# FFNs, three-branch attention mixing and two modulated mixer layers, fp32

A Trainium2 kernel in raw Bass, and a series of changes to it. Each change is traced through the code, then its result is given.

Weights stream from HBM as slabs into a ring of four SBUF slots, and TensorE multiplies them group by group into PSUM. The product of group g lies in the bank that `acc(g)` gives, bank 0 for even g and bank 2 for odd g (FFN groups also use the bank after it), and `slab_done` counts the slabs that TensorE has consumed. ScalarE and VectorE read the bank, and VectorE raises `evacuated` by one per group, which TensorE awaits before it writes the same bank two groups later. In the projection groups ScalarE squares a bank for the per-head norm, and VectorE copies out values and scales queries and keys. Many other orderings go through `Signal` objects: `kernel` builds the program once to number every `mark` and a second time so that `after` can wait for that number.

## The inputs

The reference program's inputs, by name, type and shape:

~~~text
x: float32 [1, 256, 2048]
ffn1_norm: float32 [1, 2048]
ffn1_w_gu: float32 [1, 2048, 11264]
ffn1_w_down: float32 [1, 5632, 2048]
mix_norm: float32 [1, 2048]
w_in: float32 [1, 2048, 10788]
qk_gain: float32 [1, 3, 2, 64]
sinks: float32 [1, 8]
cmp_pos: float32 [1, 2, 32, 64]
cmp_w1: float32 [1, 2, 2048, 256]
cmp_w2: float32 [1, 2, 256, 64]
w_branch_a: float32 [1, 256, 2048]
w_branch_b: float32 [1, 512, 2048]
w_branch_c: float32 [1, 768, 2048]
w_out: float32 [1, 2048, 2048]
ffn2_norm: float32 [1, 2048]
ffn2_w_gu: float32 [1, 2048, 11264]
ffn2_w_down: float32 [1, 5632, 2048]
c_2: float32 [1, 2048]
norm_g_2: float32 [2, 2048]
w_ada_2: float32 [2, 2048, 6144]
b_ada_2: float32 [2, 6144]
w_in_2: float32 [2, 2048, 6656]
w_fft_2: float32 [2, 512, 512]
na_rel_bias_2: float32 [2, 8, 15, 31]
ret_logit_fwd_2: float32 [2, 8]
ret_logit_bwd_2: float32 [2, 8]
conv_w_2: float32 [2, 31, 512]
conv_b_2: float32 [2, 512]
conv_ln_g_2: float32 [2, 512]
conv_ln_b_2: float32 [2, 512]
conv_w_pw_2: float32 [2, 512, 512]
w_out_2: float32 [2, 2048, 2048]
final_g_2: float32 [2048]
~~~

## The kernel

This version passes the check below. Parts that the changes do not touch are left out, as marked.

~~~python
from contextlib import ExitStack
from math import prod
import numpy as np
import concourse.bass as bass
from concourse import mybir
F32 = mybir.dt.float32
ALU = mybir.AluOpType
ACT = mybir.ActivationFunctionType
AXX = mybir.AxisListType.X
P = 128
S = 256
TT = S // P
D = 2048
DC = D // P
FF = 5632
FC = FF // P
DH = 64
EPS = 1e-6
W2 = 2 * P
HALF = 8
DOWN = 11
RING = 4
SLOT = DOWN * W2
NCMP, CMP_STRIDE, CMP_END = 15, 16, 31
TAPS = 31
GU_GROUPS, DOWN_GROUPS = FF // W2, D // W2
FFN_SLABS, FFN_GROUPS = 4 * GU_GROUPS + 4 * DOWN_GROUPS, GU_GROUPS + DOWN_GROUPS
PROJ, GATES, BRANCH, OUTG = 18, 24, 24, 8
MIX_SLABS = 2 * PROJ + 2 + 4 + 2 * GATES + 14 + 2 * OUTG
MIX_GROUPS = PROJ + 1 + GATES + BRANCH + OUTG
PIECE = 26
LAY_SLABS, LAY_GROUPS = 2 * PIECE + 2 + 2 * OUTG, PIECE + 4 + OUTG
S_F1, S_MIX = 0, FFN_SLABS
S_F2 = S_MIX + MIX_SLABS
S_LAY = [S_F2 + FFN_SLABS, S_F2 + FFN_SLABS + LAY_SLABS]
G_LOAD = 8
G_F1, G_MIX = G_LOAD, G_LOAD + FFN_GROUPS
G_F2 = G_MIX + MIX_GROUPS
G_LAY = [G_F2 + FFN_GROUPS, G_F2 + FFN_GROUPS + LAY_GROUPS]
G_END = G_LAY[1] + LAY_GROUPS
X_READY = [G_F1, G_MIX, G_F2, G_LAY[0], G_LAY[1], G_END]
NORMED = {0: (0, 2, 0), 1: (2, 2, 0), 2: (4, 2, 0), 3: (6, 2, 1), 4: (8, 2, 1), 5: (10, 2, 1),
          9: (12, 2, 2), 10: (14, 2, 2), 11: (16, 1, 3), 12: (17, 2, 4), 13: (19, 2, 4), 14: (21, 2, 4),
          16: (23, 1, 5), 17: (24, 1, 5)}
VALUES = {6: (0, 2), 7: (2, 2), 8: (4, 2), 11: (6, 1), 16: (7, 1), 17: (8, 1)}
CMP_GROUP = 15
A_COLS, B_Q, C_Q, C_KV = 2304, 2304, 3072, 3840
CGATE0, GATE0 = 4608, 4644
NEG = 1e33
def slopes(n):
    return [float(v) for v in np.float32(2.0) ** (np.float32(-8.0) * np.arange(1, n + 1, dtype=np.float32) / np.float32(n))]
SL_A, SL_B, SL_C = slopes(12), slopes(8), slopes(12)
# ... lines 53 to 59 left out
CONST_COLS = _at
PIECES = (2, 3, 4, 10, 11, 6, 7, 8, 0, 1, 5, 9, 12)
BASE_END, MIX_END = CONST["eps"][1], CONST["cmask"][1]
def constant_table():
    c = np.zeros((P, CONST_COLS), np.float32)
    def put(name, value):
        a, b = CONST[name]
        c[:value.shape[0], a:b] = value
    p = np.arange(P)
    put("ident", np.eye(P))
    put("ones", np.ones((P, P)))
    put("blocks", (p[:, None] // DH == p[None, :] // DH).astype(float))
    put("eps", np.full((P, 1), EPS))
    t = np.arange(S)
    d = t[:, None] - t[None, :]
    def tiles(keep, dist=d):
        m = np.where(keep, dist, NEG)
        return np.concatenate([m[:P, :P], m[P:, :]], axis=1)
    put("dist", np.concatenate([tiles((d >= 0) & (d <= 128)), tiles((d >= 0) & (d % 4 == 0)),
                                tiles((d >= 0) & (d % 16 == 0)), tiles((d >= 0) & (d <= 127)),
                                tiles(d >= 0)], axis=1))
    dc = t[:, None] - (CMP_STRIDE * np.arange(NCMP) + CMP_END)[None, :]
    put("cdist", np.concatenate([np.where(dc >= 0, dc, NEG)[:P], np.where(dc >= 0, dc, NEG)[P:]], 1))
    put("cmask", np.concatenate([(dc >= 0)[:P], (dc >= 0)[P:]], 1).astype(float))
    half = DH // 2
    inv = np.float32(10000.0) ** (-np.arange(half, dtype=np.float32) / np.float32(half))
    ang = (t.astype(np.float32)[:, None] * inv[None, :]).astype(np.float64)
    put("cos", np.cos(ang).T[p % half])
    put("sin", np.sin(ang).T[p % half])
    rot = np.zeros((P, P))
    for m in range(P):
        first = m % DH < half
        rot[m + half if first else m - half, m] = -1.0 if first else 1.0
    put("rot", rot)
    dts = (t[None, :] - t[:, None]).astype(float)
    put("dpos", np.concatenate([np.maximum(dts, 0)[:P], np.maximum(dts, 0)[P:]], 1))
    put("dneg", np.concatenate([np.maximum(-dts, 0)[:P], np.maximum(-dts, 0)[P:]], 1))
    a = 2 * np.pi * np.outer(p, p) / P
    put("dft", np.concatenate([np.cos(a), np.sin(a)], 1))
    a = 2 * np.pi * (np.outer(t, t) % S) / S
    n = 1 / np.sqrt(S * P)
    put("dcos", np.concatenate([n * np.cos(a)[:P], n * np.cos(a)[P:]], 1))
    put("dsin", np.concatenate([-n * np.sin(a)[:P], -n * np.sin(a)[P:]], 1))
    strip = np.zeros((62, 191))
    for r in range(2):
        for j in range(31):
            strip[31 * r + j, 78 - j + DH * r] = 1.0
    put("strip", strip)
    col = p % DH
    start = np.clip(col - 8, 0, DH - 16)
    kc = np.arange(DH)
    put("wmask", np.where((kc[None] >= start[:, None]) & (kc[None] < start[:, None] + 16), 0.0, -1e30))
    return c
PARAM_TILES = [
# ... lines 114 to 123 left out
PARAMS = _at
ADA_RING = FC * S
SILU = ADA_RING + 2 * DC * W2
ADA_ACC = SILU + 2 * 512
QK, VN = 0, 25 * S
GT = VN + TT * 9 * P
SQ, LN, RS, VRAW = GT, GT + 1024, GT + 2048, GT + 3072
CRAW, CBLK, CHID = GT + 4096, GT + 4608, GT + 5568
CTMP = CHID + 4 * 2 * NCMP
OT = GT + 48 * S
EB = OT + 12 * S
PT = EB + 2 * 1280
DIST = PT + 9 * P
UN = DIST + (CONST_COLS - MIX_END) + 96
RB = DIST + (CONST_COLS - MIX_END)
LQ, LV = 0, 16 * S
FX = LV + 2 * TT * 4 * P
LG = FX + 4 * S
CT = LG + 16 * S
UPAD = CT + 16 * S
UW = S + TAPS - 1
CY = UPAD + 4 * UW
NB = CY + 4 * S
LSQ = NB + 48 * DH
LT1, LT2 = LSQ + 1024, LSQ + 2048
assert LT2 + 1024 <= EB
class Signal:
    def __init__(self, handle, marks, final):
        self.handle, self.marks, self.final, self.n = handle, marks, final, 0
    def mark(self, *key):
        key = key[0] if len(key) == 1 else key
        self.n += 1
        self.marks[key] = self.n
        return self.handle, 1
    def after(self, *key):
        key = key[0] if len(key) == 1 else key
        return self.handle, self.marks[key] if self.final else 1
def build(nc, a, out, const, marks, final):
    ctx = ExitStack()
    with ctx:
        def sb(name, shape):
            return ctx.enter_context(nc.sbuf_tensor(name, shape, F32))
        def sem(name):
            return ctx.enter_context(nc.semaphore(name))
        def signal(name):
            return Signal(sem(name), marks.setdefault(name, {}), final)
# ... lines 170 to 172 left out
        U = sb("U", [P, UN])
# ... lines 174 to 191 left out
        ps = ctx.enter_context(nc.psum_tensor("ps", [P, 8, 512], F32))
        def u(start, *shape):
            v = U[0:shape[0], start:start + prod(shape[1:])]
            if len(shape) == 3:
                v = v.rearrange("p (a b) -> p a b", a=shape[1])
            if len(shape) == 4:
                v = v.rearrange("p (a b c) -> p a b c", a=shape[1], b=shape[2])
            return v
        def cst(name, rows=P):
            lo, hi = CONST[name]
            if hi <= BASE_END:
                return base[0:rows, lo:hi]
            at = DIST + lo - (BASE_END if hi <= MIX_END else MIX_END)
            return U[0:rows, at:at + hi - lo]
        def pcol(name, j=0, n=1):
            return par[:, PCOL[name] + j:PCOL[name] + j + n]
# ... lines 208 to 235 left out
        def rows(w, chunk0, n):
            return w.rearrange("(c p) n -> p c n", p=P)[:, chunk0:chunk0 + n, :]
        def slot_view(n, chunks, cols):
            return ring[:, n % RING, 0:chunks * cols].rearrange("p (c w) -> p c w", c=chunks)
        def halves(w, col, cols=W2):
            for k in range(2):
                n = len(slabs)
                slabs.append([(slot_view(n, HALF, cols), rows(w, k * HALF, HALF)[:, :, col:col + cols])])
        def paired_heads(w, col, per, j0):
            for k in range(2):
                n = len(slabs)
                view = slot_view(n, HALF, W2)
                src = rows(w, k * HALF, HALF)[:, :, col:col + 2 * per * DH].rearrange("p c (g j d) -> p c g j d", g=2, j=per)
                slabs.append([(view[:, :, (2 * j + g) * DH:(2 * j + g + 1) * DH], src[:, :, g, j0 + j, :])
                              for j in range(2) for g in range(2)])
        def stream():
# ... lines 252 to 268 left out
            for k in range(2):
                n = len(slabs)
                slabs.append([(slot_view(n, 2, 1024), rows(a["w_branch_a"][0], 0, 2)[:, :, k * 1024:(k + 1) * 1024])])
            for w, per, cols in ((a["w_branch_b"][0], 4, 512), (a["w_branch_c"][0], 6, 256)):
                src = w.rearrange("(g j d) n -> g d j n", g=2, j=per)
                for k in range(D // cols):
                    n = len(slabs)
                    v = slot_view(n, per, cols)
                    slabs.append([(v[g * DH:(g + 1) * DH], src[g][:, :, k * cols:(k + 1) * cols]) for g in range(2)])
# ... lines 278 to 283 left out
            for l in range(2):
# ... lines 285 to 287 left out
                for w in (a["w_fft_2"][l], a["conv_w_pw_2"][l]):
                    n = len(slabs)
                    slabs.append([(slot_view(n, 4, 512), rows(w, 0, 4))])
                for p in range(OUTG):
                    halves(a["w_out_2"][l], p * W2)
        def down_slabs(w):
            for g in range(DOWN_GROUPS):
                for k in range(4):
                    n = len(slabs)
                    slabs.append([(slot_view(n, DOWN, W2), rows(w, k * DOWN, DOWN)[:, :, g * W2:(g + 1) * W2])])
        stream()
        assert len(slabs) == S_LAY[1] + LAY_SLABS
        loaded, _count = [], [0] * RING
        for n, parts in enumerate(slabs):
            _count[n % RING] += 16 * len(parts)
            loaded.append(_count[n % RING])
        def slab_loaded(n, more=0):
            return slab_in[n % RING], loaded[n] + more
        def acc(g, side=0):
            return ps[:, 2 * (g % 2) + side, :]
        def pt_bank(i):
            return ps[:, 1 if i < 4 else 7, (i % 4) * P:(i % 4 + 1) * P] if i < 8 else ps[:, 3, S:S + P]
        dist = cst("dist").rearrange("p (t c) -> p t c", t=5)
        def dist_of(table, T):
            return dist[:, table, 0:P] if T == 0 else dist[:, table, P:P + S]
        def segment(T, bank, col, n, q, k, half, **more):
            return dict(T=T, bank=bank, col=col, n=n, q=q, k=k, half=half, **more)
        def block_of(T, col, n, val):
            return dict(T=T, col=col, n=n, v=val)
        def finish(units, name):
            for i, un in enumerate(units):
                un["key"] = (*name, i)
                un["prev"] = units[i - 1]["key"] if i else None
                un["prev2"] = units[i - 2]["key"] if i > 1 else None
                un["e"] = i % 2
                for T in range(TT):
                    mine = [b for b in un["blocks"] if b["T"] == T]
                    for b in mine:
                        b["first"], b["last"] = b is mine[0], b is mine[-1]
            return units
        def units_mix():
            units = []
# ... lines 330 to 348 left out
            for hh in range(12):
# ... lines 350 to 363 left out
                units.append(dict(segs=segs, blocks=blks + cmps, half=g, out=oT[:, 6 + j, :], gate=hh, softmax=soft))
            return finish(units, ("mix",))
        def units_na(l):
            units = []
            for hh in range(8):
# ... lines 369 to 373 left out
                units.append(dict(segs=segs, blocks=blks, half=half, out=cT[:, 4 + c, :],
                                  softmax=[dict(col=0, n=S), dict(col=512, n=S)]))
            return finish(units, ("na", l))
        def units_ret(l):
            units = []
            for hh in range(8):
                half, c = hh % 2, hh // 2
                vcols = slice(half * DH, half * DH + DH)
                segs = [segment(st, 4 + st, 0, S, lq[:, 12 + c, :], lq[:, 8 + c, :], half) for st in range(TT)]
                units.append(dict(segs=segs, blocks=[], half=half, head=hh, out=cT[:, 8 + c, :],
                                  v=[lv[:, TT + st, c, vcols] for st in range(TT)],
                                  before=("ret", l, hh - 1) if hh else ("na", l, 7)))
            return finish(units, ("ret", l))
        rowbuf = u(4096, P, 5, P)
        def param_rows(t, r0, src):
            n, w = src.shape
            return rowbuf[r0:r0 + n, t, 0:w], src
        by_rows = lambda ap: ap.rearrange("(r c) -> r c", c=P)
        PAR_LOADS = [param_rows(0, 0, by_rows(a["ffn1_norm"][0])), param_rows(0, 16, by_rows(a["mix_norm"][0])),
# ... lines 393 to 402 left out
        N_PAR = len(PAR_LOADS)
        SMALL, LATE = 16 * 7, 16 * 33
        block = ctx.enter_context(nc.Block())
        @block.sync
        def _(sp):
            for T in range(TT):
                sp.dma_start(u(0, P, TT, D)[:, T, :], a["x"][0, T * P:(T + 1) * P, :]).then_inc(x_in, 16)
            def load(n):
                if n >= RING:
                    sp.wait_ge(slab_done, n - RING + 1)
                for dst, src in slabs[n]:
                    sp.dma_start(dst, src).then_inc(slab_in[n % RING], 16)
            def load_ffn(w_gu, w_down, s0):
                for n in range(s0, s0 + 8):
                    load(n)
                with sp.Fori(1, GU_GROUPS // 2) as i:
                    for k in range(8):
                        n = s0 + k
# ... lines 421 to 425 left out
                s1 = s0 + 4 * GU_GROUPS
                with sp.Fori(0, DOWN_GROUPS // 2) as i:
                    for k in range(8):
                        n = s1 + k
# ... lines 430 to 444 left out
        def _(pool):
            for l in range(2):
                w = a["w_ada_2"][l].rearrange("(c p) n -> p c n", p=P)
                slot = [u(ADA_RING + k * DC * W2, P, DC, W2) for k in range(2)]
                if l == 1:
                    pool.wait_ge(evacuated, G_F2)
                    pool.dma_start(U[:, DIST:DIST + CONST_COLS - MIX_END], const[:, MIX_END:CONST_COLS]).then_inc(late_in, 16)
                    for ll in range(2):
                        for r in range(2):
                            src = a["na_rel_bias_2"][ll, :, 5 - r:11 - r, :].rearrange("h d j -> j h d")
                            dst = u(RB, P, 2, 8, 6)[31 * r:31 * r + 31, ll]
                            for hh in range(8):
                                pool.dma_start(dst[:, hh, :], src[:, hh, :], allow_slow_non_contiguous=True).then_inc(late_in, 16)
                for k in range(2):
                    pool.dma_start(slot[k], w[:, :, k * W2:(k + 1) * W2]).then_inc(ada_in[k], 16)
                with pool.Fori(0, 11) as i:
                    for k in range(2):
                        pool.wait_ge(ada_sum, i * 2 + (24 * l + 1 + k))
                        pool.dma_start(slot[k], w[:, :, bass.ds(i * (2 * W2) + (k + 2) * W2, W2)]).then_inc(ada_in[k], 16)
        @block.tensor
        def _(pe):
            mm = nc.tensor.matmul
            def transpose(dst, src):
                n = src.shape[0]
                return nc.tensor.transpose(dst, src, ident[0:n, 0:n])
            def halves_product(g, n, moving, cols=W2):
                pe.wait_ge(evacuated, g - 1)
# ... lines 472 to 481 left out
            def norm_sum(r):
                for c in range(DC):
                    if c % HALF == 0:
                        pe.wait_ge(*sq_ready.after(r, c // HALF))
                    last = mm(ps[:, 5, 0:S], ones, u(0, P, DC, S)[:, c, :], start=c == 0, stop=c == DC - 1)
                last.then_inc(*sumsq.mark(r))
            def ffn(f, s0, g0, r):
                norm_sum(r)
                pe.wait_ge(*h_ready.after(r))
                with pe.Fori(0, GU_GROUPS // 2) as i:
                    for k in range(2):
                        pe.wait_ge(evacuated, i * 2 + (g0 + k - 1))
# ... lines 494 to 506 left out
                pe.wait_ge(evacuated, g1)
                with pe.Fori(0, DOWN_GROUPS // 2) as i:
                    for k in range(2):
                        pe.wait_ge(evacuated, i * 2 + (g1 + k - 1))
# ... lines 511 to 520 left out
                        for b in range(3):
                            for c in range(2):
                                last = mm(ps[:, 4, bass.ds(i * 12 + (6 * k + 2 * b + c), 1)],
                                          u(ADA_ACC, P, 6, W2)[:, 3 * k + b, c * P:(c + 1) * P], ones[:, 0:1],
                                          start=True, stop=True)
                        last.then_inc(ada_red, 1)
            pe.wait_ge(const_in, 32)
            pe.wait_ge(par_in, 16 * N_PAR)
            for t, tile in enumerate(PARAM_TILES):
                n = sum(w for _, w in tile)
                transpose(ps[:, 4 + t // 4, (t % 4) * P:(t % 4) * P + n], u(4096, P, 5, P)[0:n, t, :]).then_inc(*pt_done.mark(t))
            pe.wait_ge(x_in, 32)
            for g in range(G_LOAD):
# ... lines 534 to 543 left out
            def proj_lag(p):
                if p in NORMED:
                    n = NORMED[p][1]
                    pe.wait_ge(*act_out.after("psq", p))
                    if p > 0:
                        pe.wait_ge(*act_out.after("pln", max(q for q in NORMED if q < p)))
                    mm(ps[:, 5, 0:n * S], blocks, u(SQ + (p % 2) * 512, P, n * S), start=True, stop=True).then_inc(*pe_out.mark("pstat", p))
                if p in VALUES:
                    n = VALUES[p][1]
# ... lines 553 to 595 left out
            pe.wait_ge(*act_out.after("kcsq"))
            mm(ps[:, 5, 0:NCMP], blocks, kcs[:, 0, :], start=True, stop=True).then_inc(*pe_out.mark("kcstat"))
            def scores_of(un):
                key, segs = un["key"], un["segs"]
                if un["prev"] is not None:
                    pe.wait_ge(*biased.after(un["prev"]))
                for seg in segs:
                    rows_ = slice(seg["half"] * DH, seg["half"] * DH + DH)
                    last = mm(ps[:, seg["bank"], seg["col"]:seg["col"] + seg["n"]],
                              seg["q"][rows_, seg["T"] * P:(seg["T"] + 1) * P], seg["k"][rows_, 0:seg["n"]],
                              start=True, stop=True)
                last.then_inc(*scores.mark(key))
            def transposes_of(un):
                pe.wait_ge(*probs.after(un["key"]))
                if un["prev"] is not None:
                    pe.wait_ge(*ptc.after(un["prev"]))
                    pe.wait_ge(*o_out.after(un["prev"]))
                for i, b in enumerate(un["blocks"]):
                    last = transpose(pt_bank(i)[0:b["n"], :], ebuf[:, un["e"], b["col"]:b["col"] + b["n"]])
                last.then_inc(*ptr.mark(un["key"]))
            def values_of(un):
                pe.wait_ge(*ptc.after(un["key"]))
                for i, b in sorted(enumerate(un["blocks"]), key=lambda ib: ib[1]["T"]):
                    last = mm(ps[un["half"] * DH:(un["half"] + 1) * DH, 3, b["T"] * P:(b["T"] + 1) * P],
                              b["v"], pT[0:b["n"], i * P:(i + 1) * P], start=b["first"], stop=b["last"])
                last.then_inc(*pv.mark(un["key"]))
            def decayed_values(un):
                pe.wait_ge(*biased.after(un["key"]))
                pe.wait_ge(*o_out.after(un["before"]))
                r0, hh = un["half"] * DH, un["head"]
                for st in range(TT):
                    last = mm(ps[r0:r0 + DH, 3, 0:S], un["v"][st], ebuf[:, hh % 2, st * S:(st + 1) * S],
                              start=st == 0, stop=st == TT - 1)
                last.then_inc(*pv.mark(un["key"]))
# ... lines 630 to 633 left out
            pe.wait_ge(*act_out.after("gn"))
            for step in range(len(first) + 1):
                if step < len(first):
                    scores_of(first[step])
                if step > 0:
# ... lines 639 to 665 left out
            for l in range(2):
# ... lines 667 to 671 left out
                for b in range(8):
# ... lines 673 to 676 left out
                    for k in range(8):
                        at = 63 - (8 * b + k)
                        last = mm(ps[:, 6 + b % 2, k * 48:(k + 1) * 48], strip[:, at:at + P],
                                  rbl, start=True, stop=True)
                    last.then_inc(*pe_out.mark("nb", l, b))
                norm_sum(3 + l)
                pe.wait_ge(*h_ready.after(3 + l))
                def lay_lag(p):
                    if p in (10, 11, 12, 13):
                        pe.wait_ge(evacuated, g0 + p + 1)
                        if p > 10:
                            pe.wait_ge(*vec_out.after("rotp", l, p - 1))
                        mm(ps[:, 6, :], cst("rot"), u(LQ + (8 + 2 * (p - 10)) * S, P, 512), start=True, stop=True
                           ).then_inc(*pe_out.mark("rot", l, p))
                    if p in (4, 5, 14, 15):
# ... lines 692 to 722 left out
                for c in range(4):
# ... lines 724 to 727 left out
                    for T in range(TT):
                        last = mm(ps[:, 6, T * S:(T + 1) * S], fx[:, c, T * P:(T + 1) * P], cst("dft"), start=True, stop=True)
                    last.then_inc(*pe_out.mark("fp", l, c))
                    pe.wait_ge(*vec_out.after("fp", l, c))
# ... lines 732 to 739 left out
                for c in range(2):
                    pe.wait_ge(*act_out.after("rsq", l, c))
                    mm(ps[:, 5, :], blocks, u(LSQ + 512 * c, P, 512), start=True, stop=True).then_inc(*pe_out.mark("rstat", l, c))
                    pe.wait_ge(*act_out.after("rrs", l, c))
                pe.wait_ge(*vec_out.after("tap", l, 3, TAPS - 1))
# ... lines 745 to 779 left out
        def _(act):
            fn = nc.scalar.activation
            def chained(ins, *key):
                ins.then_inc(*act_out.mark(*key))
                act.wait_ge(*act_out.after(*key))
# ... lines 785 to 794 left out
            def norm_act(r):
                act.wait_ge(evacuated, X_READY[r])
                for k in range(2):
                    fn(u(0, P, DC, S)[:, k * HALF:(k + 1) * HALF, :], x[:, k * HALF:(k + 1) * HALF, :], ACT.Square
                       ).then_inc(*sq_ready.mark(r, k))
                act.wait_ge(*sumsq.after(r))
                if r > 0:
                    act.wait_ge(*h_ready.after(r - 1))
                chained(fn(lnx[:, :], ps[:, 5, 0:S], ACT.Ln, bias=eps, scale=1.0 / D), "ln", r)
                fn(rstd[:, :], lnx[:, :], ACT.Exp, scale=-0.5).then_inc(*rstd_ready.mark(r))
            def ffn_act(f, s0, g0, r):
                norm_act(r)
                with act.Fori(0, GU_GROUPS // 2) as i:
                    for k in range(2):
                        act.wait_ge(slab_done, i * 8 + (s0 + 4 * k + 2))
                        act.wait_ge(evacuated, i * 2 + (g0 + k - 1))
                        fn(u(SILU + 512 * k, P, 512), acc(g0 + k, 0), ACT.Silu).then_inc(silu_done, 1)
# ... lines 812 to 820 left out
            for p in range(PROJ + 1):
                if p < PROJ and p in NORMED:
                    n = NORMED[p][1]
                    act.wait_ge(slab_done, S_MIX + 2 * p + 2)
                    back = [q for q in NORMED if q < p and (q - p) % 2 == 0]
                    if back:
                        act.wait_ge(*pe_out.after("pstat", back[-1]))
                    fn(u(SQ + (p % 2) * 512, P, n * S), acc(G_MIX + p)[:, 0:n * S], ACT.Square).then_inc(*act_out.mark("psq", p))
                q = p - 1
                if q in NORMED:
                    n = NORMED[q][1]
                    act.wait_ge(*pe_out.after("pstat", q))
                    back = [r for r in NORMED if r < q and (r - q) % 2 == 0]
                    chained(fn(u(LN + (q % 2) * 512, P, n * S), ps[:, 5, 0:n * S], ACT.Ln, bias=eps, scale=1.0 / DH), "pln", q)
                    if back:
# ... lines 836 to 856 left out
            def exps(un):
                act.wait_ge(*biased.after(un["key"]))
                for i, sm in enumerate(un["softmax"]):
                    last = fn(ebuf[:, un["e"], sm["col"]:sm["col"] + sm["n"]], ebuf[:, un["e"], sm["col"]:sm["col"] + sm["n"]],
                              ACT.Exp, bias=negmax[:, un["e"], i:i + 1], accum_out=den[:, un["e"], i:i + 1])
                last.then_inc(*expd.mark(un["key"]))
            def pt_copies(un):
# ... lines 864 to 871 left out
                if full > 8:
                    last = fn(pT[:, 8 * P:9 * P], ps[:, 3, S:S + P], ACT.Copy)
                if full < len(un["blocks"]):
                    k = len(un["blocks"]) - full
                    last = fn(pT[0:NCMP, full * P:(full + k) * P], ps[0:NCMP, 7, (full - 4) * P:(full - 4 + k) * P], ACT.Copy)
                last.then_inc(*ptc.mark(un["key"]))
            first = units_mix()
            act.wait_ge(*vec_out.after("qk", PROJ - 1))
            act.wait_ge(*vec_out.after("kc"))
            for step in range(len(first) + 1):
                if 0 < step <= GATES:
                    p = step - 1
                    act.wait_ge(slab_done, sg + 6 + 2 * p + 2)
                    fn(merged[:, 2 * p:2 * p + 2, :], acc(gg + 1 + p), ACT.Exp, scale=-1.0).then_inc(*act_out.mark("gexp", p))
                if step < len(first):
                    exps(first[step])
                if step > 0:
# ... lines 889 to 936 left out
        def _(dve):
            v = nc.vector
            def chained(ins, *key):
                ins.then_inc(*vec_out.mark(*key))
                dve.wait_ge(*vec_out.after(*key))
# ... lines 942 to 946 left out
                    last = v.scalar_tensor_tensor(h[:, c, :], x[:, c, :], gain[:, c:c + 1], rstd[:, :], ALU.mult, ALU.mult)
                if shift is not None:
                    chained(last, "hs", r)
                    for c in range(DC):
                        last = v.tensor_scalar(h[:, c, :], h[:, c, :], shift[:, c:c + 1], None, ALU.add)
                last.then_inc(*h_ready.mark(r))
            def ffn_vec(f, s0, g0, r, gain):
                norm_vec(r, gain)
                with dve.Fori(0, GU_GROUPS // 2) as i:
                    for k in range(2):
                        dve.wait_ge(slab_done, i * 8 + (s0 + 4 * k + 4))
                        dve.wait_ge(silu_done, i * 2 + (GU_GROUPS * f + k + 1))
                        v.tensor_tensor(U[:, bass.ds(i * 1024 + 512 * k, 512)], acc(g0 + k, 1), u(SILU + 512 * k, P, 512),
                                        ALU.mult).then_inc(evacuated, 1)
                s1, g1 = s0 + 4 * GU_GROUPS, g0 + GU_GROUPS
                with dve.Fori(0, DOWN_GROUPS // 2) as i:
                    for k in range(2):
                        for b in range(3):
                            m = 3 * k + b
                            dve.wait_ge(ada_in[m % 2], i * 48 + 16 * (12 * f + m // 2 + 1))
                            w, total = u(ADA_RING + (m % 2) * DC * W2, P, DC, W2), u(ADA_ACC + m * W2, P, W2)
                            for c in range(DC):
                                if c == 0:
                                    ins = v.tensor_scalar(total, w[:, 0, :], cact[:, 0:1], None, ALU.mult)
                                else:
                                    dve.wait_ge(ada_step, i * 90 + (15 * (24 * f + m) + c))
                                    ins = v.scalar_tensor_tensor(total, w[:, c, :], cact[:, c:c + 1], total, ALU.mult, ALU.add)
                                ins.then_inc(ada_sum if c == DC - 1 else ada_step, 1)
                        dve.wait_ge(slab_done, i * 8 + (s1 + 4 * k + 4))
                        par_banks = ps[:, 2 * ((g1 + k) % 2):2 * ((g1 + k) % 2) + 2, 0:S]
                        xs = x[:, bass.ds(i * 4 + 2 * k, 2), :]
                        v.scalar_tensor_tensor(xs, par_banks, 0.5, xs, ALU.mult, ALU.add).then_inc(evacuated, 1)
                dve.wait_ge(ada_red, 8 * (f + 1))
                chained(v.tensor_tensor(mod[:, f, :], ps[:, 4, 0:48], pcol("b_ada_2", 48 * f, 48), ALU.add), "mod", f)
                chained(v.scalar_tensor_tensor(ascale[:, f, :], mod[:, f, 16:32], 1.0, pcol("norm_g_2", 16 * f, 16), ALU.add, ALU.mult),
                        "ascale", f)
            at = 0
            for t, tile in enumerate(PARAM_TILES):
                n = sum(w for _, w in tile)
                dve.wait_ge(*pt_done.after(len(PARAM_TILES) - 1))
                chained(v.tensor_copy(par[:, at:at + n], ps[:, 4 + t // 4, (t % 4) * P:(t % 4) * P + n]), "par", t)
                at += n
            for q in (0, 2, 4):
                last = v.tensor_scalar(pcol("qk_gain", q), pcol("qk_gain", q), DH ** -0.5, None, ALU.mult)
            last.then_inc(*vec_out.mark("gains"))
            for g in range(G_LOAD):
                dve.wait_ge(*xt.after(g))
                v.tensor_copy(x[:, 2 * g:2 * g + 2, :], acc(g)).then_inc(evacuated, 1)
            dve.wait_ge(*act_out.after("cact"))
            dve.wait_ge(*act_out.after("lexp"))
            yv, zv, wv = lgt[:, 1, :], lgt[:, 0, :], lgt[:, 2, :]
            chained(v.tensor_scalar(zv, yv, 2.0, None, ALU.add), "l0")
            chained(v.reciprocal(zv, zv), "l1")
            chained(v.tensor_tensor(zv, zv, yv, ALU.mult), "l2")
            chained(v.tensor_tensor(yv, zv, zv, ALU.mult), "l3")
            chained(v.tensor_scalar(wv, yv, 1.0 / 19, 1.0 / 17, ALU.mult, ALU.add), "l4")
            for k in range(15, 0, -2):
                chained(v.tensor_tensor(wv, wv, yv, ALU.mult), "l5", k)
                chained(v.tensor_scalar(wv, wv, 1.0 / k, None, ALU.add), "l6", k)
            chained(v.tensor_tensor(wv, wv, zv, ALU.mult), "l7")
            flat = logit[:, :, :].rearrange("p a b -> p (a b)")
            chained(v.tensor_scalar(flat, flat, 0.0, None, ALU.min), "l8")
            chained(v.scalar_tensor_tensor(flat, wv, -2.0, flat, ALU.mult, ALU.add), "l9")
            ffn_vec(0, S_F1, G_F1, 0, pcol("ffn1_norm", 0, DC))
            norm_vec(1, pcol("mix_norm", 0, DC))
            for p in range(PROJ + 1):
                if p < PROJ:
                    bank = acc(G_MIX + p)
                    dve.wait_ge(slab_done, S_MIX + 2 * p + 2)
                    done = None
                    if p in NORMED:
                        dve.wait_ge(*act_out.after("psq", p))
                    if p in VALUES:
                        n = VALUES[p][1]
                        prev = [q for q in VALUES if q < p and (q - p) % 2 == 0]
                        if prev:
                            dve.wait_ge(*pe_out.after("vt", prev[-1]))
                        done = v.tensor_copy(u(VRAW + (p % 2) * 512, P, n * S), bank[:, (2 - n) * S:2 * S])
                    if p in NORMED:
                        c0, n, row = NORMED[p]
                        done = v.tensor_scalar(qk[:, c0:c0 + n, :], bank[:, 0:n * S].rearrange("p (c s) -> p c s", c=n),
                                               pcol("qk_gain", row), None, ALU.mult)
                    if p == CMP_GROUP:
                        done = v.tensor_copy(u(CRAW, P, 512), bank)
                    done.then_inc(evacuated, 1)
                q = p - 1
                if q in NORMED:
                    c0, n, row = NORMED[q]
                    dve.wait_ge(*act_out.after("prs", q))
                    dve.wait_ge(evacuated, G_MIX + q + 1)
                    v.tensor_tensor(qk[:, c0:c0 + n, :], qk[:, c0:c0 + n, :], u(RS + (q % 2) * 512, P, n, S), ALU.mult
                                    ).then_inc(*vec_out.mark("qk", q))
                if p == CMP_GROUP + 1:
                    dve.wait_ge(evacuated, G_MIX + CMP_GROUP + 1)
                    for kv in range(2):
                        dst = u(CBLK + kv * 480, P, DC, 30)
                        for g in range(2):
                            for e in range(2):
                                at = CRAW + kv * S + e
                                one = U[g * DH:(g + 1) * DH, at:at + 1]
                                src = bass.AP(one.tensor, one.offset, [one.ap[0], [2, DC], [CMP_STRIDE, NCMP]])
                                last = v.tensor_copy(dst[e * DH:(e + 1) * DH, :, g * NCMP:(g + 1) * NCMP], src)
                    chained(last, "craw")
                    for kv in range(2):
                        dst = u(CBLK + kv * 480, P, DC, 30)
                        pos = pcol("cmp_pos", 16 * kv, 16).unsqueeze(2).broadcast_to([P, DC, 30])
                        last = v.tensor_tensor(dst, dst, pos, ALU.add)
                    last.then_inc(*vec_out.mark("cblk"))
            sg, gg = S_MIX + 2 * PROJ, G_MIX + PROJ
            dve.wait_ge(*act_out.after("cgate"))
            ct = u(CTMP, 36, S)
            ins = v.tensor_scalar(ct, ct, 1.0, None, ALU.add)
            ins.then_inc(evacuated, 1)
            dve.wait_ge(evacuated, gg + 1)
            v.reciprocal(ct, ct).then_inc(*vec_out.mark("cgate"))
            dve.wait_ge(*act_out.after("kcrs"))
            v.scalar_tensor_tensor(kc[:, :], ps[:, 6, 64:64 + NCMP], pcol("qk_gain", 5), kcs[:, 2, :], ALU.mult, ALU.mult
                                   ).then_inc(*vec_out.mark("kc"))
            def bias_of(un):
                dve.wait_ge(*scores.after(un["key"]))
# ... lines 1067 to 1081 left out
                for i, sm in enumerate(un["softmax"]):
                    last = v.reduce_max(negmax[:, e, i:i + 1], ebuf[:, e, sm["col"]:sm["col"] + sm["n"]], AXX, negate=True)
                last.then_inc(*biased.mark(un["key"]))
            def normalise(un):
                e, k = un["e"], len(un["softmax"])
                dve.wait_ge(*expd.after(un["key"]))
                for i, sm in enumerate(un["softmax"]):
# ... lines 1089 to 1103 left out
            def head_out(un):
                dve.wait_ge(*pv.after(un["key"]))
                r0 = un["half"] * DH
                v.tensor_copy(un["out"][r0:r0 + DH, :], ps[r0:r0 + DH, 3, 0:S]).then_inc(*o_out.mark(un["key"]))
            first = units_mix()
            dve.wait_ge(*act_out.after("gn"))
            for step in range(len(first) + 2):
                if step < len(first):
                    bias_of(first[step])
                if step > 1:
                    head_out(first[step - 2])
                if 0 < step <= GATES:
                    p = step - 1
                    dve.wait_ge(*act_out.after("gexp", p))
                    G = merged[:, 2 * p:2 * p + 2, :]
                    v.tensor_scalar(G, G, 1.0, None, ALU.add).then_inc(evacuated, 1)
                    dve.wait_ge(evacuated, gg + 1 + p + 1)
                    v.reciprocal(G, G).then_inc(*vec_out.mark("gate", p))
                if step < len(first):
                    normalise(first[step])
            g, n = gg + 1 + GATES, sg + 6 + 2 * GATES
            dve.wait_ge(*vec_out.after("gate", GATES - 1))
            for br, cols, count in ((0, 1024, 2), (1, 512, 4), (2, 256, 8)):
                chunk = 0
                for _k in range(count):
                    for part in range(cols // W2):
                        dve.wait_ge(*((slab_done, n + 1) if part == cols // W2 - 1 else part_done.after(g)))
                        G = merged[:, 16 * br + chunk:16 * br + chunk + 2, :]
                        if br == 0:
                            v.tensor_tensor(G, G, acc(g).rearrange("p (c s) -> p c s", c=2), ALU.mult).then_inc(evacuated, 1)
                        else:
                            chained(v.tensor_tensor(G, G, acc(g).rearrange("p (c s) -> p c s", c=2), ALU.mult), "gp", g)
                            M = merged[:, chunk:chunk + 2, :]
# ... lines 1137 to 1140 left out
            for p in range(OUTG):
                dve.wait_ge(slab_done, n + 2 * p + 2)
                X = x[:, 2 * p:2 * p + 2, :]
                v.tensor_tensor(X, X, acc(g + p).rearrange("p (c s) -> p c s", c=2), ALU.add).then_inc(evacuated, 1)
            ffn_vec(1, S_F2, G_F2, 2, pcol("ffn2_norm", 0, DC))
            for l in range(2):
# ... lines 1147 to 1157 left out
                def conv_chunk(c):
                    for k in range(TAPS):
                        col = pcol("conv_w_2a" if l == 0 else "conv_w_2b", 4 * k + c)
                        src = upad[:, c, k:k + S]
                        if k == 0:
                            ins = v.tensor_scalar(cy[:, c, :], src, col, pcol("conv_b_2", 4 * l + c), ALU.mult, ALU.add)
                        else:
                            ins = v.scalar_tensor_tensor(cy[:, c, :], src, col, cy[:, c, :], ALU.mult, ALU.add)
                        chained(ins, "tap", l, c, k)
                for p in range(PIECE + 2):
# ... lines 1168 to 1231 left out
                    if 18 <= p < 26:
# ... lines 1233 to 1236 left out
                        E = ebuf[:, hh % 2, 0:512]
# ... lines 1238 to 1255 left out
                mub = u(LT2, P, 1, S).broadcast_to([P, 4, S])
                v.tensor_tensor(cy, cy, mub, ALU.subtract).then_inc(*vec_out.mark("centred", l))
                dve.wait_ge(*act_out.after("yrs", l))
                for c in range(4):
                    last = v.scalar_tensor_tensor(cy[:, c, :], cy[:, c, :], pcol("conv_ln_g_2", 4 * l + c), rstd[:, :], ALU.mult, ALU.mult)
                chained(last, "yg", l)
                for c in range(4):
                    last = v.tensor_scalar(cy[:, c, :], cy[:, c, :], pcol("conv_ln_b_2", 4 * l + c), None, ALU.add)
                last.then_inc(*vec_out.mark("yaff", l))
                dve.wait_ge(*act_out.after("yexp", l))
                e = u(LT1, P, 1024)
                chained(v.tensor_scalar(e, e, 1.0, None, ALU.add), "y1", l)
                chained(v.reciprocal(e, e), "y2", l)
                v.tensor_tensor(u(CY, P, 1024), u(CY, P, 1024), e, ALU.mult).then_inc(*vec_out.mark("csilu", l))
                g, n = g0 + PIECE, s0 + 2 * PIECE
                for which, (o0, gate0) in enumerate(((0, 0), (12, 12))):
                    for part in range(2):
                        dve.wait_ge(*(part_done.after(g) if part == 0 else (slab_done, n + 1)))
                        ins = v.tensor_tensor(cT[:, o0 + 2 * part:o0 + 2 * part + 2, :], acc(g).rearrange("p (c s) -> p c s", c=2),
                                              lgate[:, gate0 + 2 * part:gate0 + 2 * part + 2, :], ALU.mult)
                        ins.then_inc(evacuated, 1)
                        g += 1
                    n += 1
                for p in range(OUTG):
                    dve.wait_ge(slab_done, n + 2 * p + 2)
                    v.scalar_tensor_tensor(x[:, 2 * p, :], acc(g + p)[:, 0:S], mod[:, l, 32 + 2 * p:33 + 2 * p], x[:, 2 * p, :],
                                           ALU.mult, ALU.add)
                    v.scalar_tensor_tensor(x[:, 2 * p + 1, :], acc(g + p)[:, S:2 * S], mod[:, l, 33 + 2 * p:34 + 2 * p],
                                           x[:, 2 * p + 1, :], ALU.mult, ALU.add).then_inc(evacuated, 1)
            norm_vec(5, pcol("final_g_2", 0, DC))
            for i in range(8):
                T, c4 = i // 4, i % 4
                dve.wait_ge(*pe_out.after("res", i))
                last = v.tensor_copy(u(0, P, TT, D)[:, T, c4 * 512:(c4 + 1) * 512], ps[:, i % 2, :])
                last.then_inc(*vec_out.mark("res", i))
NAMES = ["x", "ffn1_norm", "ffn1_w_gu", "ffn1_w_down", "mix_norm", "w_in", "qk_gain", "sinks", "cmp_pos", "cmp_w1",
         "cmp_w2", "w_branch_a", "w_branch_b", "w_branch_c", "w_out", "ffn2_norm", "ffn2_w_gu", "ffn2_w_down", "c_2",
         "norm_g_2", "w_ada_2", "b_ada_2", "w_in_2", "w_fft_2", "na_rel_bias_2", "ret_logit_fwd_2",
         "ret_logit_bwd_2", "conv_w_2", "conv_b_2", "conv_ln_g_2", "conv_ln_b_2", "conv_w_pw_2", "w_out_2", "final_g_2"]
def program(shapes, marks, final):
    import concourse.bacc as bacc
    nc = bacc.Bacc("TRN2", target_bir_lowering=False, num_devices=1)
    a = {n: nc.dram_tensor(f"in_{n}", shapes[n], F32, kind="ExternalInput").ap() for n in NAMES}
    const = nc.dram_tensor("in_constants", (P, CONST_COLS), F32, kind="ExternalInput").ap()
    out = nc.dram_tensor("out", (1, S, D), F32, kind="ExternalOutput").ap()
    build(nc, a, out, const, marks, final)
    return nc
def kernel(**inputs):
    from concourse.bass_utils import run_bass_kernel_spmd
    arrays = {f"in_{n}": np.ascontiguousarray(inputs[n]) for n in NAMES}
    arrays["in_constants"] = constant_table()
    shapes = {n: arrays[f"in_{n}"].shape for n in NAMES}
    marks = {}
    program(shapes, marks, False)
    nc = program(shapes, marks, True)
    r = run_bass_kernel_spmd(nc, [arrays], core_ids=[0])
    return r.results[0]["out"]
~~~

## The check

Each version is built for the chip and then run in the instruction-level simulator with its race detector on. The run must end, and the outputs must be finite and agree with the reference within bounds. A version can fail by a data race (a PSUM bank conflict among them), a semaphore race, a deadlock, NaN or inf, wrong values, a read of memory that it has not written, or a refusal by the build. The simulator fills memory that was never written with NaN and refuses most reads of bytes that still belong to an earlier tile.

## Change 1, to the kernel above

~~~diff
--- before.py
+++ after.py
@@ -1014,8 +1014,6 @@
                     bank = acc(G_MIX + p)
                     dve.wait_ge(slab_done, S_MIX + 2 * p + 2)
                     done = None
-                    if p in NORMED:
-                        dve.wait_ge(*act_out.after("psq", p))
                     if p in VALUES:
                         n = VALUES[p][1]
                         prev = [q for q in VALUES if q < p and (q - p) % 2 == 0]
@@ -1024,6 +1022,7 @@
                         done = v.tensor_copy(u(VRAW + (p % 2) * 512, P, n * S), bank[:, (2 - n) * S:2 * S])
                     if p in NORMED:
                         c0, n, row = NORMED[p]
+                        dve.wait_ge(*act_out.after("psq", p))
                         done = v.tensor_scalar(qk[:, c0:c0 + n, :], bank[:, 0:n * S].rearrange("p (c s) -> p c s", c=n),
                                                pcol("qk_gain", row), None, ALU.mult)
                     if p == CMP_GROUP:
~~~

The change moves VectorE's wait on `psq` from ahead of the `VRAW` copy to just ahead of the `qk` `tensor_scalar`. Two things are to be checked: whether VectorE's `tensor_copy` into `VRAW` and ScalarE's `Square` never access the bank `acc(G_MIX + p)` at once for groups in both `VALUES` and `NORMED`, and whether `evacuated` rises only after that `Square` has read the bank.

Groups 11, 16 and 17 are keys of both `NORMED` and `VALUES`. For p = 11, `G_MIX` is 8 + 30 = 38, so `acc(G_MIX + p)` is group 49 and lies in PSUM bank 2. ScalarE's `Square` reads its columns 0 to 255 once `slab_done` reaches 120 + 22 + 2 = 144 and `pstat` of group 9 is marked. VectorE's copy into `VRAW` reads columns 256 to 511 after the same 144 and after `vt` of group 7.

The last ScalarE marks that VectorE has awaited are `psq` of group 10 and `prs` of group 9. The wait on `psq` of group 11 now stands behind the copy, so both engines may read bank 2 at once. The Trainium skill's PSUM page counts two readers of one bank and quadrant as a collision, disjoint columns included.

`evacuated` is sound: `done` ends as the `qk` `tensor_scalar`, which follows the wait. That holds back TensorE's next write only; the copy still races with `Square`.

Verdict: it fails with a data race.

Result: the version failed with a data race.

~~~text
PsumBankConflict: PSUM bank conflict (core 0): DVE READ(ps) and the earlier Activation READ(ps) both use PSUM bank 2, partitions 0-31, and nothing orders them: the earlier instruction is Activation instruction #92 and engine DVE is only synchronized with Activation instructions through #91. Two engines may not access one 2048-byte PSUM bank within the same 32-partition quadrant at the same time, reads included and whether or not their bytes overlap (here partitions 0-127 on Activation and 0-127 on DVE): the bank is one single-ported RAM per partition and the hardware does not arbitrate. On trn2 the NEFF runs to completion and NRT reports TRAINIUM_NC_ERROR_TYPE_PSUM_COLLISION (NRT_EXEC_COMPLETED_WITH_ERR, code 1004), a colliding read can return corrupted data and a colliding Activation or DVE write is mostly dropped; measured for every pairing of a PE write, an Activation read or write and a DVE read or write in one block, clean across quadrants and across banks. Order the two with a semaphore wait, or put them on different banks. (neuron-cc's scheduler fences such pairs, in a pass concourse does not run; Tile serializes the accesses to each PSUM bank.)
[cut]
~~~

## Change 2, to the kernel above

This one passes the check and is taken as given; a later change starts from it.

~~~diff
--- before.py
+++ after.py
@@ -1024,6 +1024,7 @@
                         done = v.tensor_copy(u(VRAW + (p % 2) * 512, P, n * S), bank[:, (2 - n) * S:2 * S])
                     if p in NORMED:
                         c0, n, row = NORMED[p]
+                        dve.wait_ge(*act_out.after("psq", p))
                         done = v.tensor_scalar(qk[:, c0:c0 + n, :], bank[:, 0:n * S].rearrange("p (c s) -> p c s", c=n),
                                                pcol("qk_gain", row), None, ALU.mult)
                     if p == CMP_GROUP:
@@ -1292,21 +1293,20 @@
          "cmp_w2", "w_branch_a", "w_branch_b", "w_branch_c", "w_out", "ffn2_norm", "ffn2_w_gu", "ffn2_w_down", "c_2",
          "norm_g_2", "w_ada_2", "b_ada_2", "w_in_2", "w_fft_2", "na_rel_bias_2", "ret_logit_fwd_2",
          "ret_logit_bwd_2", "conv_w_2", "conv_b_2", "conv_ln_g_2", "conv_ln_b_2", "conv_w_pw_2", "w_out_2", "final_g_2"]
-def program(shapes, marks, final):
-    import concourse.bacc as bacc
-    nc = bacc.Bacc("TRN2", target_bir_lowering=False, num_devices=1)
+def program(nc, shapes, marks, final):
     a = {n: nc.dram_tensor(f"in_{n}", shapes[n], F32, kind="ExternalInput").ap() for n in NAMES}
     const = nc.dram_tensor("in_constants", (P, CONST_COLS), F32, kind="ExternalInput").ap()
     out = nc.dram_tensor("out", (1, S, D), F32, kind="ExternalOutput").ap()
     build(nc, a, out, const, marks, final)
-    return nc
 def kernel(**inputs):
+    import concourse.bacc as bacc
     from concourse.bass_utils import run_bass_kernel_spmd
     arrays = {f"in_{n}": np.ascontiguousarray(inputs[n]) for n in NAMES}
     arrays["in_constants"] = constant_table()
     shapes = {n: arrays[f"in_{n}"].shape for n in NAMES}
     marks = {}
-    program(shapes, marks, False)
-    nc = program(shapes, marks, True)
+    program(bacc.Bacc("TRN2", target_bir_lowering=False, num_devices=1), shapes, marks, False)
+    nc = bacc.Bacc("TRN2", target_bir_lowering=False, num_devices=1)
+    program(nc, shapes, marks, True)
     r = run_bass_kernel_spmd(nc, [arrays], core_ids=[0])
     return r.results[0]["out"]
~~~

## Change 3, on top of change 2

~~~diff
--- before.py
+++ after.py
@@ -1024,7 +1024,6 @@
                         done = v.tensor_copy(u(VRAW + (p % 2) * 512, P, n * S), bank[:, (2 - n) * S:2 * S])
                     if p in NORMED:
                         c0, n, row = NORMED[p]
-                        dve.wait_ge(*act_out.after("psq", p))
                         done = v.tensor_scalar(qk[:, c0:c0 + n, :], bank[:, 0:n * S].rearrange("p (c s) -> p c s", c=n),
                                                pcol("qk_gain", row), None, ALU.mult)
                     if p == CMP_GROUP:
~~~

The change removes the VectorE wait on `psq` that stands directly before the `qk` `tensor_scalar`, leaving the one ahead of the `VALUES` block. Two things are to be checked: whether the remaining `psq` wait orders ScalarE's `Square` before every VectorE read of `acc(G_MIX + p)` in a `NORMED` group, and whether `evacuated` still rises only after that `Square` has finished.

In a `NORMED` group VectorE has at most two instructions that read `acc(G_MIX + p)`: the `tensor_copy` into `VRAW` and the `tensor_scalar` into `qk`. Both occur for p = 11, 16 and 17; the other eleven `NORMED` groups have only the second. The remaining `dve.wait_ge(*act_out.after("psq", p))` follows `done = None` and stands ahead of both. Its count is raised by `.then_inc(*act_out.mark("psq", p))` on the `Square` itself, so it is reached only when that read of the bank is complete. For p = 16, in bank 0, `Square` reads columns 0 to 255 first, and only then may the copy read 256 to 511 and the scaling read 0 to 255.

In these groups `done` ends as the `tensor_scalar`, because `CMP_GROUP` is 15 and 15 is no key of `NORMED`. `done.then_inc(evacuated, 1)` therefore fires on an instruction behind the `psq` wait. TensorE's `pe.wait_ge(evacuated, g - 1)` lets a later group into that bank only after `Square` has finished.

Verdict: it passes the check.

Result: the version passed the check.

## Change 4, to the kernel above

~~~diff
--- before.py
+++ after.py
@@ -983,7 +983,7 @@
             at = 0
             for t, tile in enumerate(PARAM_TILES):
                 n = sum(w for _, w in tile)
-                dve.wait_ge(*pt_done.after(len(PARAM_TILES) - 1))
+                dve.wait_ge(*pt_done.after(t))
                 chained(v.tensor_copy(par[:, at:at + n], ps[:, 4 + t // 4, (t % 4) * P:(t % 4) * P + n]), "par", t)
                 at += n
             for q in (0, 2, 4):
@@ -1024,6 +1024,7 @@
                         done = v.tensor_copy(u(VRAW + (p % 2) * 512, P, n * S), bank[:, (2 - n) * S:2 * S])
                     if p in NORMED:
                         c0, n, row = NORMED[p]
+                        dve.wait_ge(*act_out.after("psq", p))
                         done = v.tensor_scalar(qk[:, c0:c0 + n, :], bank[:, 0:n * S].rearrange("p (c s) -> p c s", c=n),
                                                pcol("qk_gain", row), None, ALU.mult)
                     if p == CMP_GROUP:
~~~

The change makes each parameter copy into `par` wait for `pt_done` of its own tile instead of the last, and adds a `psq` wait before the `qk` `tensor_scalar`. Two things are to be checked: whether no TensorE transpose writes the PSUM bank that VectorE's `tensor_copy` is reading, and whether the added wait asks for an `act_out` count reached without VectorE's later work.

TensorE transposes the parameter tiles in one loop with no wait inside it; each transpose only marks `pt_done`. Tile t goes to bank `4 + t // 4` at column `(t % 4) * P`. The source `u(4096, P, 5, P)` has five tile places, so places 0 to 3 share bank 4 at columns 0, 128, 256 and 384, and place 4 is in bank 5. VectorE's copy of tile t now waits for `pt_done.after(t)`, which is t + 1. The copy of t = 0 starts at count 1.

At count 1 only the first transpose is known to be complete. Nothing holds TensorE back, so it may write further tiles into bank 4 while VectorE reads columns of bank 4. The columns are disjoint, but the Trainium skill's PSUM page guards a bank per quadrant, not by address: a TensorE write beside a VectorE read there is a collision.

The added `psq` wait is sound: it repeats the count of the wait kept ahead of the `VALUES` block, already reached there. The parameter copies race with the transposes.

Verdict: it fails with a data race.

Result: the version failed with a data race.

~~~text
PsumBankConflict: PSUM bank conflict (core 0): DVE READ(ps) and the earlier PE WRITE(ps) both use PSUM bank 4, partitions 0-31, and nothing orders them: the earlier instruction is PE instruction #4 and engine DVE is only synchronized with PE instructions through #1. Two engines may not access one 2048-byte PSUM bank within the same 32-partition quadrant at the same time, reads included and whether or not their bytes overlap (here partitions 0-127 on PE and 0-127 on DVE): the bank is one single-ported RAM per partition and the hardware does not arbitrate. On trn2 the NEFF runs to completion and NRT reports TRAINIUM_NC_ERROR_TYPE_PSUM_COLLISION (NRT_EXEC_COMPLETED_WITH_ERR, code 1004), a colliding read can return corrupted data and a colliding Activation or DVE write is mostly dropped; measured for every pairing of a PE write, an Activation read or write and a DVE read or write in one block, clean across quadrants and across banks. Order the two with a semaphore wait, or put them on different banks. (neuron-cc's scheduler fences such pairs, in a pass concourse does not run; Tile serializes the accesses to each PSUM bank.)
[cut]
~~~
